# A change to a kernel

A Trainium2 kernel in raw Bass. Each change is traced through the code before it is run; then its result is given, and at the end why.

## The inputs

From the reference program:

~~~python
D_MODEL = 1024
BATCH = 1
SEQ = 256
DEPTH = 1
HG_HEADS = 8
HG_KEY_DIM = 128
HG_VAL_DIM = D_MODEL // HG_HEADS
HG_KEY = HG_HEADS * HG_KEY_DIM
HG_VAL = HG_HEADS * HG_VAL_DIM
HG_CHUNK = 64
SG_GROUPS = 8
SG_GROUP_DIM = 64
SG_WIDTH = SG_GROUPS * SG_GROUP_DIM
SG_CHUNK = 128
FFN_HIDDEN = ((8 * D_MODEL // 3 + 255) // 256) * 256
PLE_DIM = 256
EPS = 1e-6
IN_SPLITS = (HG_KEY, HG_KEY, HG_KEY, HG_VAL, HG_VAL, SG_WIDTH, SG_WIDTH, D_MODEL, D_MODEL)
N_IN = HG_KEY * 3 + HG_VAL * 2 + SG_WIDTH * 2 + D_MODEL * 2
HEAD_DIM_A = 64
N_HEADS_A = 8
WIDTH_A = N_HEADS_A * HEAD_DIM_A
DILATED_BRANCHES = ((128, 1), (512, 4), (2048, 16))
N_HEADS_B = 8
QK_NOPE_DIM = 64
QK_ROPE_DIM = 32
V_HEAD_DIM = 64
QK_HEAD_DIM_B = QK_NOPE_DIM + QK_ROPE_DIM
Q_LORA_RANK = 768
KV_LORA_RANK = 256
WIDTH_B = N_HEADS_B * V_HEAD_DIM
ROPE_THETA = 10000.0
MIX_WIDTH = WIDTH_A + WIDTH_B
D_FF = 4 * D_MODEL
REL_BUCKETS = 32
REL_MAX_DIST = 2048
Q_BLOCK = 128
IN_WIDTH = sum(IN_SPLITS_2)
def setup_inputs(seed=0):
    out = dict(first_inputs(seed))
    for name, value in second_inputs(seed + 1).items():
        if name != "x":
            out[name + "_2"] = value
    return out
def setup_inputs(seed=0):
    import zlib
    import numpy as np
    out = dict(_drawn_inputs(seed))
    spreads = {}
    factors = {'sg_ln_b': 5.306,
     'norm_mix_g_2': 5.322,
     'qnorm_a_g_2': 8.0,
     'knorm_a_g_2': 8.0,
     'cq_norm_g_2': 8.0,
     'ckv_norm_g_2': 8.0,
     'qnorm_b_g_2': 8.0,
     'knorm_b_g_2': 8.0,
     'norm_ffn_g_2': 5.669}
    for name, (base, spread) in spreads.items():
        noise = np.random.default_rng([zlib.crc32(name.encode()), seed]).standard_normal(out[name].shape)
        drawn = base * np.exp(spread * noise) if base else spread * noise
        out[name] = __import__('jax').numpy.asarray(drawn.astype(out[name].dtype))
    for name, factor in factors.items():
        out[name] = (out[name] * factor).astype(out[name].dtype)
    return out
~~~

## The kernel

This version passes the check below. Parts that the changes do not touch are left out, as marked.

~~~python
from contextlib import ExitStack
import numpy as np
import concourse.bass as bass
from concourse import mybir
F32 = mybir.dt.float32
F32R = mybir.dt.float32r
I32 = mybir.dt.int32
ALU = mybir.AluOpType
ACT = mybir.ActivationFunctionType
AX = mybir.AxisListType.X
P = 128
T = 256
D = 1024
DT = D // P
UNIT = 2048
RING = 3
SLOTS = 4
HEADS = 8
FFN = 2816
FFN2 = 4096
EPS = 1e-6
# ... lines 22 to 28 left out
PAIRS1 = FFN // 256
U_PG = U_F1 + 3 * PAIRS1
U_CQ = U_PG + 4
U_CKV, U_QA, U_KR, U_KA = U_CQ + 3, U_CQ + 4, U_CQ + 6, U_CQ + 7
U_VA, U_UK, U_UQ = U_CQ + 9, U_CQ + 11, U_CQ + 12
# ... lines 34 to 62 left out
def banks_of(u):
    if u in (U_WB, U_WB + 1, U_PLE) or U_UK <= u:
        return ()
    if U_F1 <= u < U_PG:
# ... lines 67 to 71 left out
    before, count = [], [0] * RING
    for u in range(UNITS):
        before.append(tuple(count))
        for b in banks_of(u):
            count[b] += 1
    return before
# ... lines 78 to 93 stand in the diff
    return (u - U_Q[0]) // 6 * 4 + (u - U_Q[0]) % 6 - 2
def before(kind, stage):
    stages = list(SIGNALS[kind])
    return sum(SIGNALS[kind][s] for s in stages[:stages.index(stage)])
def hgrn_schedule():
    steps = {}
    for g, first in enumerate((10, 18)):
        for lv in range(9):
            steps.setdefault(first + lv, []).append(("level", g, lv))
# ... lines 103 to 108 left out
def build_blocks(nc, w, xT, pT, par, cst, lvl, sgw, sgb, lnr, rel, oneh, maskb, pos, out):
    scratch = nc.dram_tensor("bias_scratch", [HEADS, 512], F32, kind="Internal").ap()
    ctx = ExitStack()
    with ctx:
# ... lines 113 to 115 left out
        def sem(name):
            if name not in sems:
                sems[name] = ctx.enter_context(nc.semaphore(name))
            return sems[name]
        whi = sb("whi", [P, SLOTS, UNIT], F32R)
        with nc.sbuf_tensor("raw", [P, SLOTS, UNIT], F32) as raw:
            pass
        wlo = sb("wlo", [P, SLOTS, UNIT], F32R)
        xh = sb("xh", [P, 20, T], F32R)
        xl = sb("xl", [P, 20, T], F32R)
# ... lines 126 to 131 left out
        rx = sb("rx", [P, 2, P])
        bcs = sb("bcs", [P, T])
        nt = sb("nt", [P, 4, 32])
        eps_s = sb("eps_s", [P, 4])
        rtok = sb("rtok", [P, len(NORMS), 4])
        gqk = sb("gqk", [P, 1])
        half_s = sb("half_s", [P, 4])
        nti = sb("nti", [P, 32], I32)
        rs = sb("rs", [P, 32])
        ps = [ctx.enter_context(nc.psum_tensor(f"ps{b}", [P, 512], F32)) for b in range(8)]
        def view(at, tiles, inner=T):
            return work[:, at * T:(at + tiles) * T].rearrange("p (n t) -> p n t", t=inner)
        def col(name, k=0, a=0, b=P):
            return par_s[a:b, PAR[name] + k:PAR[name] + k + 1]
        def two(ap):
            return ap.rearrange("p (a t) -> p a t", a=2)
        def alternating(pair, level, first, start=0, tokens=4 * T):
# ... lines 149 to 152 left out
        ident = cst_s[:, C_ID:C_ID + P]
# ... lines 154 to 158 left out
        sgw_s, sgb_s = view(64, 4, P), view(68, 2, P)
        vn = view(28, 4, 512)
        bout = view(84, 4)
        G = []
        for g in range(2):
            a = 28 * g
            G.append(dict(q=view(a, 4), Q=(view(a + 4, 4), view(a + 8, 4)),
                          K=(view(a + 12, 4), view(a + 16, 4)), F=(view(a + 20, 4), view(a + 24, 4)),
                          ksum=view(56 + 8 * g, 4), Kc=view(68 - 8 * g, 4),
                          S=work[:, (56 + 8 * g) * T:(64 + 8 * g) * T].rearrange("p (s h t) -> p s h t", s=2, t=T)))
        zi = view(72, 8, D)
        t1 = view(80, 4, 512)
        ga, zg, gb = view(4, 8), view(12, 8), view(20, 8)
        sqo = [view(56, 4), view(52, 4)]
        rxo = view(32, 8, P)
# ... lines 174 to 179 stand in the diff
        silu = work[:, 72 * T:74 * T]
        hid = [view(74, 2), view(76, 2), view(78, 2)]
        gated = work[:, 32 * T:34 * T]
        sgate = view(74, 4, 512)
        gtmp = work[:, 78 * T:80 * T]
        bias = view(0, 8)
        qa, ka = view(8, 4), view(12, 4)
        sqA, kxA = view(16, 8), view(16, 4, 512)
        va, vb = view(24, 4, 512), view(28, 4, 512)
        bcs2, rxc = view(56, 2), view(58, 2, P)
        c8, sqc, yc = view(32, 8), view(48, 8), view(64, 8)
        qb, kb, qsw, sqq, sqk = view(48, 8), view(56, 8), view(64, 8), view(72, 8), view(32, 8)
        kxB = view(32, 6, 96)
        ms, rh = (nt[:, 2 * i:2 * i + 2, :].rearrange("p a n -> p (a n)") for i in range(2))
# ... lines 194 to 206 left out
        def _(sp):
# ... lines 208 to 213 left out
            for u in range(1, UNITS):
                if u >= SLOTS:
                    sp.wait_ge(sem("unit_used"), u + 1 - SLOTS)
                sp.dma_start(raw[:, u % SLOTS, :], w[stored(u)]).then_inc(sem(f"raw_in{u % SLOTS}"), 16)
# ... lines 218 to 222 left out
        def _(pool):
# ... lines 224 to 229 left out
            nc.gpsimd.memset(half_s[:, :], -0.5).then_inc(sem("half"), 1)
            pool.wait_ge(sem("half"), 1)
            def token_factors(n):
                pool.wait_ge(sem("eps_added"), n + 1)
                w = 4 if NORMS[n] == "c" else 2
                nc.gpsimd.tensor_tensor(rtok[:, n, 0:w], eps_s[:, 0:w], half_s[:, 0:w], ALU.pow).then_inc(sem("rtok"), 1)
            token_factors(0)
            pool.wait_ge(sem("norm_stats"), before("st", "o") + 1)
            pool.dma_start(pT_s, pT).then_inc(sem("p_in"), 16)
            def residual(name, k):
                t = slice(2 * k, 2 * k + 2)
                pool.wait_ge(sem(name + "_y"), k + 1)
                nc.gpsimd.tensor_tensor(x[:, t, :], x[:, t, :], tmp2[:, t, :], ALU.add).then_inc(sem(name + "_xp"), 1)
            token_factors(1)
# ... lines 244 to 255 stand in the diff
            pool.wait_ge(sem("bvec"), 1)
            pool.dma_start(scratch, bvec[0:HEADS, 0, :]).then_inc(sem("scr_out"), 16)
# ... lines 258 to 265 stand in the diff
                nc.gpsimd.tensor_tensor(rh[:, a:a + n], ms[:, a:a + n], half_s[:, 0:1].broadcast_to([P, n]), ALU.pow)\
                    .then_inc(sem(name + "_fac"), 1)
                pool.wait_ge(sem(name + "_fac"), 1)
            def rotate(j):
                pool.wait_ge(sem("uq_ev"), j + 1)
                q_, w_ = qb[64:96, 2 * j:2 * j + 2, :], qsw[64:96, 2 * j:2 * j + 2, :]
# ... lines 272 to 274 left out
                nc.gpsimd.tensor_tensor(q_, q_, w_, ALU.add).then_inc(sem("q_rot"), 1)
                pool.wait_ge(sem("q_rot"), j + 1)
            head_factors("sa", 0, 32)
            pool.wait_ge(sem("rope"), 1)
            head_factors("sk", 32, 16)
            for j in range(4):
                rotate(j)
# ... lines 282 to 288 stand in the diff
            def split_hi(u):
                slot = u % SLOTS
                act.wait_ge(sem(f"raw_in{slot}"), 16 * (u // SLOTS + (slot > 0)))
                A(whi[:, slot, :], raw[:, slot, :], ACT.Copy).then_inc(sem("hi_ready"), 1)
            def ahead(u):
                if u + RING < UNITS:
                    split_hi(u + RING)
            def filled(u):
                act.wait_ge(sem("unit_used"), u + 1)
            def evac(u, outs, func, b=None, **kw):
                b = u % RING if b is None else b
                src = two(ps[b][:, :]) if len(outs.shape) == 3 else ps[b][:, :]
                return A(outs, src, func, **kw).then_inc(sem(f"evac{b}"), 1)
# ... lines 302 to 307 left out
            def gained_hi(name, gain, dst, k):
                for t in (2 * k, 2 * k + 1):
                    ins = A(xh[:, dst + t, :], x[:, t, :], ACT.Copy, scale=col(gain, t))
                ins.then_inc(sem("act_hi"), 1)
            def activated(u, dst, func, source=None, last=True, **kw):
                act.wait_ge(sem(f"evac{u % RING}"), FILLS[u][u % RING] + 1)
                ins = A(dst, dst if source is None else source, func, **kw)
                if last:
                    ins.then_inc(sem("z_act"), 1)
            def bc_copy(name):
                act.wait_ge(sem("norm_bc"), before("bc", name) + 1)
                A(bcs[:, :], ps[7][:, T:2 * T], ACT.Copy).then_inc(sem("norm_bcs"), 1)
# ... lines 320 to 323 left out
            for half in range(2):
                cols = slice(half * UNIT // 2, (half + 1) * UNIT // 2)
                act.wait_ge(sem(f"raw_half{half}"), 16)
                A(whi[:, 0, cols], raw[:, 0, cols], ACT.Copy).then_inc(sem(("first_hi", "hi_ready")[half]), 1)
# ... lines 328 to 331 left out
            for k in range(2):
                A(sq1[:, 4 * k:4 * k + 4, :], x[:, 4 * k:4 * k + 4, :], ACT.Square).then_inc(sem("norm_sq"), 1)
# ... lines 334 to 339 left out
            act.wait_ge(sem("rtok"), 1)
# ... lines 341 to 348 left out
            def both_ways(g, lv):
# ... lines 350 to 354 left out
                A(kc, alternating(G[g]["K"], lv, 0), ACT.Copy).then_inc(sem("Kc"), 1)
            def hgrn_act(kind, g, lv):
                H = G[g]
                if kind == "level" and (g, lv) == (1, 1):
                    both_ways(g, lv)
                if kind == "level" and lv in (0, 8):
                    act.wait_ge(sem(f"lv_mm{g}"), lv + 1)
                    for s in range(2):
                        cols = (s if lv == 0 else 1 - s) * P
                        A(H["S"][:, s, :, cols:cols + P], ps[3 + 2 * g + s][:, :].rearrange("p (h t) -> p h t", h=4),
                          ACT.Copy).then_inc(sem(f"lv_copy{g}"), 1)
                if kind == "pv":
                    act.wait_ge(sem(f"pv_mm{g}"), 1)
                    for s in range(2):
                        src = ps[3 + 2 * g + s][:, :].rearrange("p (h t) -> p h t", h=2)
                        A(H["q"][:, 2 * s:2 * s + 2, :], src, ACT.Copy)
                        A(sqo[g][:, 2 * s:2 * s + 2, :], src, ACT.Square).then_inc(sem(f"o_sq{g}"), 1)
            for u in range(4, 32):
# ... lines 373 to 376 left out
                if u < U_ZI:
                    g, r = divmod(u - 4, 6)
                    part, m = divmod(r, 2)
                    H = G[g]
                    if part == 0:
                        activated(u, H["q"][:, 2 * m:2 * m + 2, :], ACT.Silu)
                    else:
# ... lines 384 to 386 left out
                        A(K_, K_, ACT.Sigmoid, scale=-1.0).then_inc(sem("z_k"), 1)
                        act.wait_ge(sem("lb"), 1)
                        act.wait_ge(sem("z_k"), k_index(u) + 1)
                        for h in (2 * m, 2 * m + 1):
# ... lines 391 to 393 left out
                            ins = A(H["K"][part - 1][:, h, :], H["K"][part - 1][:, h, :], ACT.Copy, scale=lb[:, 2, c:c + 1])
                        ins.then_inc(sem("gates"), 1)
# ... lines 396 to 407 left out
                if u == 7:
                    act.wait_ge(sem("b_out"), 1)
                    A(xh[:, 16:20, :], bout, ACT.Copy).then_inc(sem("b_hi"), 1)
                if u == U_GB + 1:
                    split_x("a", afull, 8, 2, 1)
            def merged_hi(m):
                act.wait_ge(sem("act_y"), before("y", "m") + m + 1)
                A(xh[:, 2 * m:2 * m + 2, :], merged[:, 2 * m:2 * m + 2, :], ACT.Copy).then_inc(sem("act_hi"), 1)
# ... lines 416 to 422 left out
            for m in range(4):
                u = U_WOUT + m
                filled(u)
                A(sq2[:, 2 * m:2 * m + 2, :], two(ps[u % RING][:, :]), ACT.Square).then_inc(sem("mix_sq"), 1)
                for t in range(2):
                    ins = A(mix[:, 2 * m + t, :], ps[u % RING][:, t * T:(t + 1) * T], ACT.Copy, scale=col("mix_post", 2 * m + t))
                ins.then_inc(sem(f"evac{u % RING}"), 1)
                ahead(u)
                if m == 1:
                    act.wait_ge(sem("p_in"), 16)
                    A(xh[:, 16:18, :], pT_s, ACT.Copy).then_inc(sem("p_hi"), 1)
            for k in range(4):
# ... lines 435 to 439 left out
                A(sq3[:, 2 * k:2 * k + 2, :], x[:, 2 * k:2 * k + 2, :], ACT.Square).then_inc(sem("norm_sq"), 1)
            ahead(U_PLE)
            filled(U_PLE)
            for b in range(4):
                A(plx[:, 2 * b:2 * b + 2, :], two(ps[3 + b][:, :]), ACT.Copy).then_inc(sem("ple_copy"), 1)
# ... lines 445 to 447 left out
            def hidden_hi(j, hidden_name, tile, slot_h):
                act.wait_ge(sem(hidden_name + "_y"), j + 1)
                A(xh[:, tile:tile + 2, :], hid[slot_h], ACT.Copy).then_inc(sem(hidden_name + "_hi"), 1)
            split_hi(U_F1 + RING)
            split_hi(U_F1 + 1 + RING)
            bc_copy("n3")
            silu_pair(0)
            hidden_hi(0, "hid", 0, 0)
            for j in range(1, PAIRS1):
# ... lines 457 to 459 left out
                split_hi(u + 1 + RING)
                hidden_hi(j, "hid", 2 * (j % 2), j % 2)
                split_hi(u + 2 + RING)
            for b in range(4):
                if b < 3:
# ... lines 465 to 480 stand in the diff
                filled(u)
                evac(u, sgate[:, m % 2, :], ACT.Sigmoid)
                if m < 3:
                    ahead(u)
                act.wait_ge(sem("pg_x"), m + 1)
                gained_hi("n5", "mix2", 8, m)
                A(sq3[:, 2 * m:2 * m + 2, :], x[:, 2 * m:2 * m + 2, :], ACT.Square).then_inc(sem("norm_sq"), 1)
            ahead(U_PG + 3)
            def evacuated(u):
                act.wait_ge(sem(f"evac{u % RING}"), FILLS[u][u % RING] + 1)
            def latents_sq(m):
                evacuated(U_CQ + m)
                A(sqc[:, 2 * m:2 * m + 2, :], c8[:, 2 * m:2 * m + 2, :], ACT.Square).then_inc(sem("c_sq"), 1)
# ... lines 494 to 497 left out
            def latents_hi(i):
                k = LATENTS[i]
                act.wait_ge(sem("act_y"), before("y", "c") + i + 1)
                A(xh[:, 2 * k:2 * k + 2, :], yc[:, 2 * k:2 * k + 2, :], ACT.Copy).then_inc(sem("act_hi"), 1)
# ... lines 502 to 508 left out
            act.wait_ge(sem("norm_bc"), before("bc", "c") + 1)
            A(bcs2[:, :, :], two(ps[7][:, :]), ACT.Copy).then_inc(sem("norm_bcs"), 1)
# ... lines 511 to 524 left out
            act.wait_ge(sem(f"evac{U_KR % RING}"), FILLS[U_KR][U_KR % RING] + 1)
            act.wait_ge(sem("act_lo"), before("lo", "c") + 4)
            A(sqk[64:96, :, :], kr[64:96, 0:1, :].broadcast_to([32, HEADS, T]), ACT.Square).then_inc(sem("kr_sq"), 1)
# ... lines 528 to 537 left out
            def softmax_exp(p):
                act.wait_ge(sem("head_max"), p + 1)
                for hh in range(2):
                    for s in range(2):
                        sl = slice(0, P) if s == 0 else slice(P, 384)
                        k = 2 * hh + s
                        A(probs[:, 2 * (p % 2) + hh, sl], probs[:, 2 * (p % 2) + hh, sl], ACT.Exp,
                          bias=smx[:, p % 2, 1, k:k + 1], accum_out=smx[:, p % 2, 2, k:k + 1]).then_inc(sem("head_exp"), 1)
            def probs_copy(p):
                act.wait_ge(sem("head_tr"), p + 1)
                for hh in range(2):
                    A(probsT[:, 2 * (p % 2) + hh, :], ps[5 + hh][:, 0:384], ACT.Copy).then_inc(sem("head_trc"), 1)
            def heads_hi(p):
                act.wait_ge(sem("head_pv"), p + 1)
                A(xh[:, 8 + p, :], ps[7][:, 0:T], ACT.Copy).then_inc(sem("head_mh"), 1)
            def keys_evac(j):
# ... lines 554 to 558 left out
                hs = slice(2 * j, 2 * j + 2)
                A(sqk[0:64, hs, :], src, ACT.Square)
                A(kb[0:64, hs, :], src, ACT.Copy, scale=col("kb", 0, 0, 64)).then_inc(sem("uk_ev"), 1)
            def queries_evac(j):
# ... lines 563 to 565 left out
                    filled(U_UQ + 2)
                b = j % RING
                src = ps[b][0:96, :].rearrange("p (h t) -> p h t", h=2)
                hs = slice(2 * j, 2 * j + 2)
                A(qsw[64:96, hs, :], ps[b][96:128, :].rearrange("p (h t) -> p h t", h=2), ACT.Copy)
                A(sqq[0:96, hs, :], src, ACT.Square)
# ... lines 572 to 578 stand in the diff
                keys_evac(j)
            ahead(U_VA + 1)
            probs_copy(0)
            softmax_exp(1)
            ahead(U_UK)
            heads_hi(0)
# ... lines 585 to 603 left out
            for m in range(4):
                act.wait_ge(sem("wo_x"), 4 + m + 1)
                gained_hi("n6", "ffn2", 0, m)
                A(sq3[:, 2 * m:2 * m + 2, :], x[:, 2 * m:2 * m + 2, :], ACT.Square).then_inc(sem("norm_sq"), 1)
            ahead(U_WO + 3)
            def relu_pair(j, u, bank):
                act.wait_ge(sem("unit_used"), u + 1)
# ... lines 611 to 624 left out
        def _(dve):
            V = nc.vector
            chained = [0]
            def count(ins):
                chained[0] += 1
                ins.then_inc(sem("dve_chain"), 1)
            def link(ins):
                count(ins)
                dve.wait_ge(sem("dve_chain"), chained[0])
            def split_lo(u):
                slot = u % SLOTS
# ... lines 636 to 641 left out
            def evacuated(u):
                b = u % RING
                dve.wait_ge(sem(f"evac{b}"), FILLS[u][b] + 1)
# ... lines 645 to 654 left out
            def norm_factors(name, n, w=2):
                dve.wait_ge(sem("norm_stats"), before("st", name) + 1)
                V.tensor_scalar(eps_s[:, 0:w], ps[7][:, 0:w], EPS, None, ALU.add).then_inc(sem("eps_added"), 1)
                dve.wait_ge(sem("rtok"), n + 1)
                V.tensor_copy((rx if w == 2 else rxc)[:, :, :], rtok[:, n, 0:w].unsqueeze(2).broadcast_to([P, w, P])).then_inc(sem("norm_factors"), 1)
            def fold(sq):
                for n in (4, 2, 1):
                    ins = V.tensor_tensor(sq[:, 0:n, :], sq[:, 0:n, :], sq[:, n:2 * n, :], ALU.add)
                    if n > 1:
                        link(ins)
                ins.then_inc(sem("folded"), 1)
            def fold_pair(sq, k):
                if k:
                    link(V.tensor_tensor(sq[:, 0:2, :], sq[:, 0:2, :], sq[:, 2 * k:2 * k + 2, :], ALU.add))
                if k == 3:
                    V.tensor_tensor(sq[:, 0, :], sq[:, 0, :], sq[:, 1, :], ALU.add).then_inc(sem("folded"), 1)
            def gained_lo(name, gain, dst, k):
                dve.wait_ge(sem("act_hi"), before("hi", name) + k + 1)
                for t in (2 * k, 2 * k + 1):
                    ins = V.scalar_tensor_tensor(xl[:, dst + t, :], x[:, t, :], col(gain, t), xh[:, dst + t, :].bitcast(F32),
                                                 ALU.mult, ALU.subtract)
                ins.then_inc(sem("act_lo"), 1)
            def factors_by_tile(n):
                return bcs[:, :].unsqueeze(1).broadcast_to([P, n, T])
            def scaled(u, dst):
                dve.wait_ge(sem("unit_used"), u + 1)
                V.tensor_tensor(dst, two(ps[u % RING][:, :]), factors_by_tile(2), ALU.mult).then_inc(sem(f"evac{u % RING}"), 1)
# ... lines 682 to 702 left out
            dve.wait_ge(sem("norm_sq"), 2)
# ... lines 704 to 740 left out
            def tree_update(g, lv):
                H = G[g]
# ... lines 743 to 756 left out
            def hgrn_dve(kind, g, lv):
                H = G[g]
# ... lines 759 to 777 left out
            for u in range(2, 32):
# ... lines 779 to 815 left out
                    dve.wait_ge(sem("norm_stats"), before("st", "o") + 1)
                    rsqrt(ps[7][:, 0:16], rs[:, 0:16], 16)
                    V.tensor_copy(rxo, rs[:, 0:16].unsqueeze(2).broadcast_to([P, 16, P])).then_inc(sem("norm_factors"), 1)
                if u == U_GB + 1:
                    for h in range(HEADS):
                        if h % 2 == 0:
                            dve.wait_ge(sem("norm_bc"), before("bc", "o") + h // 2 + 1)
# ... lines 823 to 829 left out
                if u == 7:
                    dve.wait_ge(sem("b_hi"), 1)
                    V.tensor_tensor(xl[:, 16:20, :], bout, xh[:, 16:20, :].bitcast(F32), ALU.subtract).then_inc(sem("b_lo"), 1)
            def merged_lo(k):
                dve.wait_ge(sem("act_hi"), before("hi", "m") + k + 1)
                V.tensor_tensor(xl[:, 2 * k:2 * k + 2, :], merged[:, 2 * k:2 * k + 2, :],
                                xh[:, 2 * k:2 * k + 2, :].bitcast(F32), ALU.subtract).then_inc(sem("act_lo"), 1)
            activated(U_GB + 3)
            for n in range(2):
                u = U_WB + n
                dve.wait_ge(sem("unit_used"), u + 1)
                for b in range(2):
                    t = slice(4 * n + 2 * b, 4 * n + 2 * b + 2)
                    V.tensor_tensor(mtmp[:, t, :], gb[:, t, :], two(ps[3 + 2 * n + b][:, :]), ALU.mult).then_inc(sem("gated_b"), 1)
                ahead(u)
            dve.wait_ge(sem("gated_b"), 4)
            for m in range(4):
# ... lines 847 to 850 left out
                dve.wait_ge(sem("unit_used"), u + 1)
                V.tensor_tensor(ga[:, t, :], ga[:, t, :], two(ps[u % RING][:, :]), ALU.mult).then_inc(sem(f"evac{u % RING}"), 1)
                evacuated(u)
                V.tensor_tensor(merged[:, t, :], mtmp[:, t, :], ga[:, t, :], ALU.add).then_inc(sem("act_y"), 1)
# ... lines 855 to 860 left out
            for m in range(4):
                dve.wait_ge(sem("mix_sq"), m + 1)
                fold_pair(sq2, m)
                if m == 2:
                    dve.wait_ge(sem("p_hi"), 1)
                    V.tensor_tensor(xl[:, 16:18, :], pT_s, xh[:, 16:18, :].bitcast(F32), ALU.subtract).then_inc(sem("p_lo"), 1)
# ... lines 867 to 871 left out
            dve.wait_ge(sem("norm_bc"), before("bc", "n2") + 1)
            fac = ps[7][:, T:2 * T].unsqueeze(1).broadcast_to([P, 2, T])
            for k in range(4):
                t = slice(2 * k, 2 * k + 2)
                V.tensor_tensor(tmp2[:, t, :], mix[:, t, :], fac, ALU.mult).then_inc(sem("n2_y"), 1)
                if k == 0:
                    dve.wait_ge(sem("n2_y"), 1)
                    V.tensor_tensor(x[:, t, :], x[:, t, :], tmp2[:, t, :], ALU.add).then_inc(sem("n2_x"), 1)
# ... lines 880 to 884 left out
            for k in range(4):
                dve.wait_ge(sem("norm_sq"), before("sq", "n3") + k + 1)
                fold_pair(sq3, k)
            ahead(U_PLE)
            def gate_scaled(j, u, bank):
                dve.wait_ge(sem("unit_used"), u + 1)
                if not isinstance(j, int) or j >= 1:
                    dve.wait_ge(sem("gated"), j)
                V.tensor_tensor(two(silu), two(ps[bank][:, :]), factors_by_tile(2), ALU.mult).then_inc(sem("gate_r"), 1)
            def hidden(j, slot_h, u_up, bank):
# ... lines 895 to 897 left out
                V.tensor_tensor(two(gated), two(silu), factors_by_tile(2), ALU.mult).then_inc(sem("gated"), 1)
                dve.wait_ge(sem("unit_used"), u_up + 1)
# ... lines 900 to 902 left out
                V.tensor_tensor(hid[slot_h], two(gated), two(ps[bank][:, :]), ALU.mult).then_inc(sem("hid_y"), 1)
# ... lines 904 to 910 left out
            dve.wait_ge(sem("norm_bcs"), before("bcs", "n3") + 1)
# ... lines 912 to 915 left out
            for j in range(1, PAIRS1):
                u = U_F1 + 3 * j - 1
                gate_scaled(j, u, u % RING)
                split_lo(u + RING)
                split_lo(u + 1 + RING)
                hidden(j, j % 2, u + 1, (u + 1) % RING)
                hidden_lo(j, j % 2, "hid", 0)
                split_lo(u + 2 + RING)
            def x_lo(k):
# ... lines 925 to 950 stand in the diff
                    gained_lo("n5", "mix2", 8, m - 1)
                evacuated(u)
                if m:
                    dve.wait_ge(sem("pg_x"), m)
                link(V.tensor_tensor(two(gtmp),
                                     two(sgate[:, m % 2, :]), plx[:, 2 * m:2 * m + 2, :], ALU.mult))
                V.tensor_tensor(x[:, 2 * m:2 * m + 2, :], x[:, 2 * m:2 * m + 2, :],
                                two(gtmp), ALU.add).then_inc(sem("pg_x"), 1)
# ... lines 959 to 963 left out
            gained_lo("n5", "mix2", 8, 3)
            dve.wait_ge(sem("bv_mm"), 1)
            V.tensor_copy(bvec[0:HEADS, 0, :], ps[3][0:HEADS, :]).then_inc(sem("bvec"), 1)
            for k in range(4):
                dve.wait_ge(sem("norm_sq"), before("sq", "n5") + k + 1)
# ... lines 969 to 975 stand in the diff
                if width:
                    V.tensor_scalar(ms[:, a:a + n], src, float(width), float(width * EPS), ALU.mult, ALU.add).then_inc(sem(name + "_eps"), 1)
                else:
                    V.tensor_scalar(ms[:, a:a + n], src, EPS, None, ALU.add).then_inc(sem(name + "_eps"), 1)
            def logits_row(p):
# ... lines 981 to 983 left out
                if p >= 4:
                    dve.wait_ge(sem(f"sq{p - 4}_fac"), 1)
# ... lines 986 to 1009 left out
            def heads_lo(p):
                dve.wait_ge(sem("head_mh"), p + 1)
                V.tensor_tensor(xl[:, 8 + p, :], ps[7][:, 0:T], xh[:, 8 + p, :].bitcast(F32), ALU.subtract)\
# ... lines 1013 to 1017 left out
            dve.wait_ge(sem("norm_bcs"), before("bcs", "n5") + 1)
            for m in range(4):
                scaled(U_CQ + m, c8[:, 2 * m:2 * m + 2, :])
                dve.wait_ge(sem("c_sq"), m + 1)
                if m in (1, 2):
                    link(V.tensor_tensor(sqc[:, 0:2, :], sqc[:, 0:2, :], sqc[:, 2 * m:2 * m + 2, :], ALU.add))
                if m >= 2:
# ... lines 1025 to 1031 stand in the diff
                k = LATENTS[i]
                for t in (2 * k, 2 * k + 1):
                    gain = col("cq", t) if t < 6 else col("ckv", t - 6)
                    ins = V.scalar_tensor_tensor(yc[:, t, :], c8[:, t, :], gain, bcs2[:, t // 6, :], ALU.mult, ALU.mult)
                    if t % 2:
                        ins.then_inc(sem("act_y"), 1)
                    else:
                        count(ins)
            def latents_lo(i):
                k = LATENTS[i]
                dve.wait_ge(sem("act_hi"), before("hi", "c") + i + 1)
                V.tensor_tensor(xl[:, 2 * k:2 * k + 2, :], yc[:, 2 * k:2 * k + 2, :], xh[:, 2 * k:2 * k + 2, :].bitcast(F32),
# ... lines 1044 to 1056 left out
            V.tensor_tensor(k_, ps[U_KR % RING][64:96, 0:T], bcs[64:96, :], ALU.mult).then_inc(sem(f"evac{U_KR % RING}"), 1)
# ... lines 1058 to 1060 left out
            V.tensor_tensor(gqk[:, :], col("qa"), col("ka"), ALU.mult).then_inc(sem("red"), 1)
# ... lines 1062 to 1085 left out
            V.tensor_scalar(sink[64:96, 0, :], sink[64:96, 0, :], col("kb_swap", 0, 64, 96), sgn, ALU.mult, ALU.mult).then_inc(sem("rope"), 1)
# ... lines 1087 to 1096 left out
            V.tensor_scalar(ms2[:, :, 8:16], st2[:, :, 8:16], EPS, None, ALU.add).then_inc(sem("sa_eps"), 1)
# ... lines 1098 to 1102 left out
            for b in range(2):
                dve.wait_ge(sem("sa_bc"), b + 1)
                V.scalar_tensor_tensor(ka[:, 2 * b:2 * b + 2, :], ka[:, 2 * b:2 * b + 2, :], gqk[:, 0:1],
                                       two(ps[3 + b][:, :]), ALU.mult, ALU.mult).then_inc(sem("ka_n"), 1)
# ... lines 1107 to 1151 left out
            dve.wait_ge(sem("unit_used"), U_WO + 1)
# ... lines 1153 to 1160 left out
            dve.wait_ge(sem("unit_used"), U_WO + 2)
# ... lines 1162 to 1174 left out
            for m, bank in enumerate((2, 1, 0, 3)):
                if m % 2 == 0:
                    dve.wait_ge(sem("wo_bank"), m // 2 + 1)
                else:
                    dve.wait_ge(sem("unit_used"), U_WO + 3 + m // 2)
# ... lines 1180 to 1184 left out
            def relu_square(j, slot_h, slot):
# ... lines 1186 to 1188 left out
                V.tensor_tensor(hid[slot_h], two(silu),
                                two(ps[slot][:, :]), ALU.mult).then_inc(sem("hid2_y"), 1)
# ... lines 1191 to 1193 left out
            dve.wait_ge(sem("norm_sq"), before("sq", "n6") + 4)
            fold(sq3)
            for j in range(1, PAIRS2):
                u0 = U_F2 + 2 * j - 1
                ahead(u0)
                relu_square(j, j % 3, u0 % RING)
# ... lines 1200 to 1206 stand in the diff
            for b in range(4):
                if b < 3:
                    dve.wait_ge(sem("out_bank"), b + 1)
                else:
                    dve.wait_ge(sem("unit_used"), UNITS)
                link(V.tensor_tensor(tmp2[:, 2 * b:2 * b + 2, :], two(ps[3 + b][:, :]), factors_by_tile(2), ALU.mult))
                V.tensor_tensor(x[:, 2 * b:2 * b + 2, :], x[:, 2 * b:2 * b + 2, :], tmp2[:, 2 * b:2 * b + 2, :],
                                ALU.add).then_inc(sem("out_ready"), 1)
        @block.tensor
        def _(pe):
            mm = nc.tensor.matmul
            def mm3(out, slot, at, tile, start, stop, width=P, skip=False):
                hi = whi[:, slot, at:at + width]
                mm(out, hi, xh[:, tile, :], start=start, stop=False, skip_group_check=skip)
                mm(out, hi, xl[:, tile, :], start=False, stop=False, skip_group_check=skip)
# ... lines 1222 to 1224 left out
            def bank_free(u, b):
                if FILLS[u][b]:
                    pe.wait_ge(sem(f"evac{b}"), FILLS[u][b])
            def used(ins):
                ins.then_inc(sem("unit_used"), 1)
# ... lines 1230 to 1252 left out
            def token_major(u0, base, x_name=None, between=None, inside=None):
                for n in range(2):
# ... lines 1255 to 1259 left out
                    for s in range(2):
                        o = ps[(u0 + s) % RING][:, :]
                        for k in range(4):
# ... lines 1263 to 1265 left out
                            xs = slice(s * P, (s + 1) * P)
                            wc = slice(512 * k, 512 * k + 512)
                            first, end = n == 0 and k == 0, n == 1 and k == 3
# ... lines 1269 to 1276 left out
            def idle_products(bank, n):
                for _ in range(n):
                    mm(ps[bank][:, P:2 * P], ident, ident, start=True, stop=True)
            def norm_stats(name, sq):
                pe.wait_ge(sem("folded"), list(FOLDED).index(name) + 1)
                for s in range(2):
                    last = mm(ps[7][:, s:s + 1], sq[:, 0, s * P:(s + 1) * P], mean_col(MEAN_D), start=True, stop=True)
                last.then_inc(sem("norm_stats"), 1)
            def norm_bc(name):
                pe.wait_ge(sem("norm_factors"), before("rx", name) + 1)
                for s in range(2):
                    last = mm(ps[7][:, T + s * P:T + (s + 1) * P], rx[:, s, :], ident, start=True, stop=True)
                last.then_inc(sem("norm_bc"), 1)
            def first_products(half):
                pairs = [(s, 2 * half + k) for s in range(2) for k in range(2)]
                o = [ps[(U_ZV + s) % RING][:, :] for s in range(2)]
                xs = [slice(s * P, (s + 1) * P) for s in range(2)]
# ... lines 1294 to 1307 left out
            for s in range(2):
                o = ps[(U_ZV + s) % RING][:, :]
                for k in range(4):
                    if s == 0 and k % 2 == 0:
                        pe.wait_ge(sem("act_lo"), before("lo", "n1") + 3 + k // 2)
                    xs = slice(s * P, (s + 1) * P)
                    wc = slice(512 * k, 512 * k + 512)
# ... lines 1315 to 1332 left out
            def hgrn_pe(kind, g, lv):
                H = G[g]
# ... lines 1335 to 1361 left out
                if kind == "pv":
                    pe.wait_ge(sem(f"lv_copy{g}"), 4)
                    for h in range(4):
                        for s in range(2):
                            hh = 4 * g + h
                            if h == 0 and s == 0:
                                for uu in (U_ZI + 1, U_ZI + 3):
                                    for v in (uu - 1, uu):
                                        pe.wait_ge(sem(f"evac{v % RING}"), FILLS[v][v % RING] + 1)
# ... lines 1371 to 1373 left out
            for u in range(U_ZU, U_WB):
# ... lines 1375 to 1387 left out
                if u == U_GB:
# ... lines 1389 to 1394 left out
                    last.then_inc(sem("norm_stats"), 1)
                if u == U_GB + 1:
                    pe.wait_ge(sem("norm_factors"), before("rx", "o") + 1)
                    for h in range(HEADS):
                        for s in range(2):
                            last = mm(ps[3 + h // 2][:, (h % 2) * T + s * P:(h % 2) * T + (s + 1) * P], rxo[:, 2 * h + s, :],
                                      ident, start=True, stop=True)
                        if h % 2:
                            last.then_inc(sem("norm_bc"), 1)
# ... lines 1404 to 1430 left out
            def last_down(slot, base, signal):
                for b in range(4):
                    for m in (2 * b, 2 * b + 1):
                        for kk in range(2):
                            last = mm3(ps[3 + b][:, (m % 2) * T:(m % 2 + 1) * T], slot, (8 * kk + m) * P, base + kk,
                                       False, kk == 1, skip=True)
                    if b < 3:
                        last.then_inc(sem(signal), 1)
                    else:
                        used(last)
            def down(slot, base, first):
                for kk in range(2):
                    for m in range(DT):
                        start = first and kk == 0 and m % 2 == 0
# ... lines 1445 to 1450 stand in the diff
                        between()
                    for k in range(8):
                        last = mm3(ps[u % RING][:, m * T:(m + 1) * T], u % SLOTS, (8 * m + k) * P, base + k, k == 0, k == 7)
                return last
            first_unit(U_F1, 8, "n3")
            two_tiles(U_F1 + 1, 8)
            norm_stats("n3", sq3)
            def ffn1_step(j, u):
                first = j == 1
                pe.wait_ge(sem("lo_ready"), u + 1)
                if not first:
                    pe.wait_ge(sem("gate_r"), j)
                used(pair_tiles(u, 8, between=(lambda: norm_bc("n3")) if first else None))
                pe.wait_ge(sem("lo_ready"), u + 2)
                if first:
                    pe.wait_ge(sem("gate_r"), 1)
                else:
                    pe.wait_ge(sem("hid_y"), j)
                used(pair_tiles(u + 1, 8))
                pe.wait_ge(sem("lo_ready"), u + 3)
# ... lines 1471 to 1487 stand in the diff
                else:
                    two_tiles(U_PG + m, 0)
                if m == 2:
                    pe.wait_ge(sem("rel_in"), 16)
                    pe.wait_ge(sem("oneh_in"), 16)
                    mm(ps[3][0:HEADS, :], rel_s[0:33, 0, 0:HEADS], oneh_s[0:33, 0, :], start=True, stop=True)\
                        .then_inc(sem("bv_mm"), 1)
            def latent_stats():
                pe.wait_ge(sem("c_folded"), 2)
                pe.wait_ge(sem("norm_bcs"), before("bcs", "n5") + 1)
                for which, t, c in ((MEAN_CQ, 0, 0), (MEAN_CKV, 6, 2)):
                    for s in range(2):
                        last = mm(ps[7][:, c + s:c + s + 1], sqc[:, t, s * P:(s + 1) * P], mean_col(which), start=True, stop=True)
                last.then_inc(sem("norm_stats"), 1)
            def latent_bc():
                pe.wait_ge(sem("norm_factors"), before("rx", "c") + 1)
                for c in range(4):
                    last = mm(ps[7][:, c * P:(c + 1) * P], rxc[:, c, :], ident, start=True, stop=True)
                last.then_inc(sem("norm_bc"), 1)
# ... lines 1507 to 1515 left out
            def dilated_bc():
                pe.wait_ge(sem("sa_kx"), 1)
                for j in range(4):
                    for s in range(2):
                        last = mm(ps[3 + j // 2][:, (j % 2) * T + s * P:(j % 2) * T + (s + 1) * P], kxA[:, s, j * P:(j + 1) * P],
                                  ident, start=True, stop=True)
# ... lines 1522 to 1524 left out
            two_tiles(U_CQ + 1, 8, between=lambda: norm_stats("n5", sq3))
            two_tiles(U_CQ + 2, 8, between=lambda: norm_bc("n5"))
# ... lines 1527 to 1537 left out
            for s in range(2):
                b = (u + 1 + s) % RING
                bank_free(u, b)
                for k in range(2):
                    xs = slice(s * P, (s + 1) * P)
                    wc = slice(1024 + 512 * k, 1536 + 512 * k)
# ... lines 1544 to 1580 left out
            def pv(p):
# ... lines 1582 to 1587 left out
                elif 2 <= p < 6:
                    pe.wait_ge(sem(f"sq{p - 2}_eps"), 1)
# ... lines 1590 to 1745 left out
def _weights(a):
    f = lambda n: np.asarray(a[n], np.float32) if a[n].ndim == 2 else np.asarray(a[n][0], np.float32)
    w = f("w_in")
    q, ff, fb, zi, zg, zu, zv, ga, gb = np.split(w, np.cumsum([1024] * 5 + [512] * 2 + [1024]), axis=1)
# ... lines 1750 to 1754 left out
    gate, up, down = f("w_gate"), f("w_up"), f("w_down")
# ... lines 1756 to 1762 left out
    qa, ka, va, cq, ckv, kr = np.split(w2, np.cumsum([512, 512, 512, 768, 256]), axis=1)
# ... lines 1764 to 1840 left out
~~~

## The check

Each version is built for the chip and then run in the instruction-level simulator with its race detector on. The run must end, and the outputs must be finite and agree with the reference within bounds. A version can fail by a data race, a semaphore race, a deadlock, NaN or inf, wrong values, a read of memory that it has not written, or a refusal by the build. The simulator fills memory that was never written with NaN and refuses most reads of bytes that still belong to an earlier tile.

## Change 1, to the kernel above

~~~diff
--- before.py
+++ after.py
@@ -78,16 +78,17 @@
 FILLS = fill_counts()
 SIGNALS = {
     "sq": dict(n1=2, n3=4, n4=4, n5=4, n6=4),
-    "st": dict(n1=1, o=1, n2=1, n3=1, n4=1, n5=1, c=1, n6=1),
-    "rx": dict(n1=1, o=1, n2=1, n3=1, n4=1, n5=1, c=1, n6=1),
-    "bc": dict(n1=1, o=4, n2=1, n3=1, n4=1, n5=1, c=1, n6=1),
+    "st": dict(n1=1, o=1, n2=1, n3=1, n5=1, c=1, n6=1),
+    "rx": dict(n1=1, o=1, n2=1, n3=1, n5=1, c=1, n6=1),
+    "bc": dict(n1=1, o=4, n2=1, n3=1, n5=1, c=1, n6=1),
     "bcs": dict(n1=1, n3=1, n5=1, c=1, n6=1),
     "y": dict(a=2, m=4, c=4),
     "hi": dict(n1=4, a=2, m=4, n3=4, ff=4, n5=4, c=4, n6=4),
     "lo": dict(n1=4, a=2, m=4, n3=4, ff=4, n5=4, c=4, n6=4),
 }
-FOLDED = ("n1", "n2", "n3", "n4", "n5", "n6")
-NORMS = ("n1", "n2", "n3", "n4", "n5", "c", "n6")
+FOLDED = ("n1", "n2", "n3", "n5", "n6")
+NORMS = ("n1", "n2", "n3", "n5", "c", "n6")
+TURNED = (3, 4, 7, 0)
 def z_index(u):
     return u - U_ZU if u < U_ZI else u - U_ZU - 4
 def k_index(u):
@@ -174,6 +175,8 @@
         afull = view(40, 8)
         merged, mtmp = view(48, 8), view(56, 8)
         mix, sq2, tmp2 = view(0, 8), view(8, 8), view(16, 8)
+        ytok, ysq, diag = view(0, 8, D), view(8, 8, 512), view(16, 1, P)
+        ffsum, ffvar, fffac = nt[:, 0, 0:4], nt[:, 1, 0:2], nt[:, 2, 0:2]
         sq3 = view(24, 8)
         plx = view(56, 8)
         pT_s = view(80, 2)
@@ -244,12 +247,11 @@
             for k in range(1, 4):
                 residual("n2", k)
             token_factors(2)
-            token_factors(3)
-            for k in range(1, 4):
-                residual("ff", k)
+            for t in range(2):
+                pool.wait_ge(sem("ff_eps"), t + 1)
+                nc.gpsimd.tensor_tensor(fffac[:, t:t + 1], ffvar[:, t:t + 1], half_s[:, 0:1], ALU.pow).then_inc(sem("ff_fac"), 1)
             pool.wait_ge(sem("p_lo"), 1)
-            pool.wait_ge(sem("ff_x"), 1)
-            pool.wait_ge(sem("ff_xp"), 3)
+            pool.wait_ge(sem("ff_x"), 8)
             pool.dma_start(oneh_s[0:33, 0, :], oneh).then_inc(sem("oneh_in"), 16)
             pool.wait_ge(sem("rel_one"), 1)
             pool.dma_start(rel_s[0:32, 0, 0:HEADS], rel).then_inc(sem("rel_in"), 16)
@@ -258,8 +260,8 @@
             pool.wait_ge(sem("scr_out"), 16)
             pool.dma_start(bias[:, :, :], bass.AP(scratch.tensor, 0, [[1, P], [512, HEADS], [1, T]])).then_inc(sem("bias_in"), 16)
             pool.dma_start(ang[64:96, 0, :].bitcast(I32), pos[0:1, :].broadcast_to([32, T])).then_inc(sem("pos_in"), 16)
+            token_factors(3)
             token_factors(4)
-            token_factors(5)
             pool.dma_start(maskb_s[:, 0, :], maskb).then_inc(sem("maskb_in"), 16)
             def head_factors(name, a, n):
                 pool.wait_ge(sem(name + "_eps"), 1)
@@ -282,7 +284,7 @@
                 head_factors(f"sq{j}", 48 + 4 * j, 4)
             for s in ("bias_in", "pos_in", "maskb_in"):
                 pool.wait_ge(sem(s), 16)
-            token_factors(6)
+            token_factors(5)
         @block.scalar
         def _(act):
             A = nc.scalar.activation
@@ -465,16 +467,10 @@
                     act.wait_ge(sem("ff_bank"), b + 1)
                 else:
                     filled(U_PG - 1)
-                A(sq2[:, 2 * b:2 * b + 2, :], two(ps[3 + b][:, :]), ACT.Square).then_inc(sem("norm_sq"), 1)
-                for t in range(2):
-                    ins = A(mix[:, 2 * b + t, :], ps[3 + b][:, t * T:(t + 1) * T], ACT.Copy, scale=col("ffn_post", 2 * b + t))
-                ins.then_inc(sem("ff_copy"), 1)
+                A(ysq[:, b, :], ps[3 + b][:, :], ACT.Square, accum_out=ffsum[:, b:b + 1]).then_inc(sem("norm_sq"), 1)
             ahead(U_PG - 1)
             for k in range(4):
-                if k == 0:
-                    act.wait_ge(sem("ff_x"), 1)
-                else:
-                    act.wait_ge(sem("ff_xp"), k)
+                act.wait_ge(sem("ff_x"), 2 * k + 2)
                 A(xh[:, 2 * k:2 * k + 2, :], x[:, 2 * k:2 * k + 2, :], ACT.Copy).then_inc(sem("act_hi"), 1)
             for m in range(4):
                 u = U_PG + m
@@ -572,7 +568,7 @@
                 A(qb[0:96, hs, :], src, ACT.Copy, scale=col("qb", 0, 0, 96)).then_inc(sem("uq_ev"), 1)
             filled(U_VA + 1)
             for s in range(2):
-                evac(U_VA + s, va[:, s, :], ACT.Copy, scale=rtok[:, 4, s:s + 1])
+                evac(U_VA + s, va[:, s, :], ACT.Copy, scale=rtok[:, 3, s:s + 1])
             keys_evac(0)
             softmax_exp(0)
             for j in range(1, 4):
@@ -925,26 +921,38 @@
                 dve.wait_ge(sem("act_hi"), before("hi", "ff") + k + 1)
                 V.tensor_tensor(xl[:, 2 * k:2 * k + 2, :], x[:, 2 * k:2 * k + 2, :], xh[:, 2 * k:2 * k + 2, :].bitcast(F32),
                                 ALU.subtract).then_inc(sem("act_lo"), 1)
+            def token_copy(b):
+                dve.wait_ge(sem("norm_sq"), before("sq", "n4") + b + 1)
+                V.tensor_copy(ytok[:, b // 2, (b % 2) * 512:(b % 2 + 1) * 512], ps[3 + b][:, :]).then_inc(sem("ff_copy"), 1)
+            def token_mean(t):
+                dve.wait_ge(sem("norm_sq"), before("sq", "n4") + 2 * t + 2)
+                link(V.tensor_tensor(ffvar[:, t:t + 1], ffsum[:, 2 * t:2 * t + 1], ffsum[:, 2 * t + 1:2 * t + 2], ALU.add))
+                V.tensor_scalar(ffvar[:, t:t + 1], ffvar[:, t:t + 1], 1.0 / D, EPS, ALU.mult, ALU.add).then_inc(sem("ff_eps"), 1)
+            def token_diag(t):
+                dve.wait_ge(sem("ff_fac"), t + 1)
+                V.tensor_scalar(diag[:, t, :], ident, fffac[:, t:t + 1], None, ALU.mult).then_inc(sem("ff_diag"), 1)
+            def token_residual(m):
+                if m % 2 == 0:
+                    dve.wait_ge(sem("ff_turned"), m // 2 + 1)
+                V.scalar_tensor_tensor(x[:, m, :], ps[TURNED[m // 2]][:, (m % 2) * T:(m % 2 + 1) * T], col("ffn_post", m),
+                                       x[:, m, :], ALU.mult, ALU.add).then_inc(sem("ff_x"), 1)
+            token_copy(0)
+            token_mean(0)
+            token_copy(1)
+            token_diag(0)
+            token_copy(2)
+            token_mean(1)
+            token_copy(3)
+            token_diag(1)
             for k in range(4):
-                dve.wait_ge(sem("norm_sq"), before("sq", "n4") + k + 1)
-                fold_pair(sq2, k)
-            norm_factors("n4", 3)
-            dve.wait_ge(sem("norm_bc"), before("bc", "n4") + 1)
-            for k in range(4):
-                t = slice(2 * k, 2 * k + 2)
-                dve.wait_ge(sem("ff_copy"), k + 1)
-                V.tensor_tensor(tmp2[:, t, :], mix[:, t, :], fac, ALU.mult).then_inc(sem("ff_y"), 1)
-                if k == 0:
-                    dve.wait_ge(sem("ff_y"), 1)
-                    V.tensor_tensor(x[:, t, :], x[:, t, :], tmp2[:, t, :], ALU.add).then_inc(sem("ff_x"), 1)
-                if k >= 2:
-                    x_lo(k - 2)
-            x_lo(2)
+                token_residual(2 * k)
+                token_residual(2 * k + 1)
+                if k:
+                    x_lo(k - 1)
             x_lo(3)
             ahead(U_PG - 1)
             dve.wait_ge(sem("ple_copy"), 4)
-            dve.wait_ge(sem("ff_x"), 1)
-            dve.wait_ge(sem("ff_xp"), 3)
+            dve.wait_ge(sem("ff_x"), 8)
             for m in range(4):
                 u = U_PG + m
                 if m:
@@ -969,7 +977,7 @@
                 fold_pair(sq3, k)
             ahead(U_PG + 3)
             ahead(U_CQ)
-            norm_factors("n5", 4)
+            norm_factors("n5", 3)
             ahead(U_CQ + 1)
             redn = [0]
             def factor_input(name, src, a, n, width):
@@ -1025,7 +1033,7 @@
                     t = 0 if m == 2 else 6
                     V.tensor_tensor(sqc[:, t, :], sqc[:, t, :], sqc[:, t + 1, :], ALU.add).then_inc(sem("c_folded"), 1)
                     ahead(U_CQ + m)
-            norm_factors("c", 5, 4)
+            norm_factors("c", 4, 4)
             def scaled_heads(m):
                 scaled((U_QA, U_QA + 1, U_KA, U_KA + 1)[m], (qa if m < 2 else ka)[:, 2 * (m % 2):2 * (m % 2) + 2, :])
             def latents(i):
@@ -1200,7 +1208,7 @@
                 hidden_lo(j, j % 3, "hid2", 8)
                 ahead(u0 + 1)
                 if j == PAIRS2 - 3:
-                    norm_factors("n6", 6)
+                    norm_factors("n6", 5)
             dve.wait_ge(sem("norm_bcs"), before("bcs", "n6") + 1)
             link(V.tensor_tensor(bcs[:, :], bcs[:, :], bcs[:, :], ALU.mult))
             dve.wait_ge(sem("wo_x"), 8)
@@ -1445,6 +1453,13 @@
                         last = mm3(ps[3 + m // 2][:, (m % 2) * T:(m % 2 + 1) * T], slot, (8 * kk + m) * P, base + kk,
                                    start, False, skip=True)
                 return last
+            def token_down(slot, base, s, c, kk, first, end):
+                xs = slice(s * P, (s + 1) * P)
+                wc = slice(1024 * kk + 512 * c, 1024 * kk + 512 * c + 512)
+                o = ps[3 + 2 * s + c][:, :]
+                mm(o, xh[:, base + kk, xs], whi[:, slot, wc], start=first, stop=False, skip_group_check=True)
+                mm(o, xl[:, base + kk, xs], whi[:, slot, wc], start=False, stop=False, skip_group_check=True)
+                return mm(o, xh[:, base + kk, xs], wlo[:, slot, wc], start=False, stop=end, skip_group_check=True)
             def pair_tiles(u, base, between=None):
                 for m in range(2):
                     if between and m:
@@ -1471,17 +1486,38 @@
                 pe.wait_ge(sem("hid_lo"), j)
                 if first:
                     pe.wait_ge(sem("ple_copy"), 4)
-                used(down((u + 2) % SLOTS, 2 * ((j - 1) % 2), first))
+                for kk in range(2):
+                    for s in range(2):
+                        for c in range(2):
+                            last = token_down((u + 2) % SLOTS, 2 * ((j - 1) % 2), s, c, kk, first and kk == 0, False)
+                used(last)
             for j in range(1, PAIRS1):
                 ffn1_step(j, U_F1 + 3 * j - 1)
             arrived(U_PG - 1)
             pe.wait_ge(sem("hid_lo"), PAIRS1)
-            last_down((U_PG - 1) % SLOTS, 2 * ((PAIRS1 - 1) % 2), "ff_bank")
-            idle_products(0, 14)
-            norm_stats("n4", sq2)
-            idle_products(0, 5)
-            norm_bc("n4")
-            idle_products(0, 9)
+            for s in range(2):
+                for c in range(2):
+                    for kk in range(2):
+                        last = token_down((U_PG - 1) % SLOTS, 2 * ((PAIRS1 - 1) % 2), s, c, kk, False, kk == 1)
+                    if 2 * s + c < 3:
+                        last.then_inc(sem("ff_bank"), 1)
+                    else:
+                        used(last)
+            def turned(s, m):
+                return mm(ps[TURNED[m // 2]][:, (m % 2) * T + s * P:(m % 2) * T + (s + 1) * P], ytok[:, s, m * P:(m + 1) * P],
+                          diag[:, s, :], start=True, stop=True)
+            pe.wait_ge(sem("ff_copy"), 2)
+            pe.wait_ge(sem("ff_diag"), 1)
+            for m in range(8):
+                turned(0, m)
+            idle_products(2, 5)
+            pe.wait_ge(sem("ff_copy"), 4)
+            pe.wait_ge(sem("ff_diag"), 2)
+            for m in range(8):
+                last = turned(1, m)
+                if m % 2:
+                    last.then_inc(sem("ff_turned"), 1)
+            idle_products(2, 6)
             for m in range(4):
                 if m == 0:
                     first_unit(U_PG, 0, "ff")
~~~

### Trace

1. The diff, hunk by hunk.
- Constants: `n4` leaves `st`, `rx`, `bc`, `FOLDED` and `NORMS` but stays in `sq` (4). `TURNED = (3, 4, 7, 0)` is added.
- Views: `ytok` is work 0..8T as [P,2,1024], `ysq` 8T..16T as [P,4,512], `diag` 16T..17T as [P,2,128]. `ffsum`, `ffvar`, `fffac` are columns of `nt`.
- Pool: the n4 factors and three `ff` residuals give way to two `pow` ops on `ff_eps`/`ff_fac`; later indices drop by one.
- ACT: squares each bank with `accum_out`; x copies wait on `ff_x`; `rtok[:, 3]` feeds `va`.
- DVE: copies, means, diagonals, residuals; index shifts for n5, c, n6.
- PE: `token_down` replaces `down` and `last_down` in the first FFN; `turned` products; idle products move to bank 2.

2. Counts of the shared semaphores. `norm_stats`, `norm_factors`, `norm_bc`, `folded`, `eps_added` and `rtok` each lose exactly one increment, since `fold_pair(sq2, k)`, `norm_factors("n4", 3)`, `norm_stats("n4", sq2)` and `norm_bc("n4")` are gone from this stage. `NORMS` is now n1=0, n2=1, n3=2, n5=3, c=4, n6=5. DVE calls 3, 4, 5 for n5, c, n6; Pool calls `token_factors(3)`, `(4)`, `(5)` in that order. `NORMS[4] == "c"` gives width 4, matching `norm_factors("c", 4, 4)`. `norm_sq` still gets four increments here: 6 before, 10 after, so n5 waits from 11. The `va` scale needs n5's factors, column 3. Consistent.

3. Weight orientation. The old product takes columns `(8 * kk + m) * P`; the new one takes `1024 * kk + 512 * c`, the same bytes grouped as four tiles. The output is xh[hidden, tokens]^T times W[hidden, 512 features], so [128 tokens, 512 features] in bank `3 + 2s + c`. All three terms (xh·whi, xl·whi, xh·wlo) are present. For kk=1, c=1 the slice is 1536..2048, within UNIT.

4. Accumulation flags. At j=1, kk=0 the first product on each of banks 3..6 has start=True and covers all 512 columns and 128 partitions. Later products have start=False; the last unit ends with `kk == 1`. No second group opens in these banks meanwhile, so the whole-bank clear of the bits, as the Trainium skill's PSUM page describes it, hurts nothing. The wait on `ple_copy` 4 before the first is kept.

5. Last unit against readers. For (s,c) = (0,0), (0,1), (1,0), `ff_bank` rises after both kk; (1,1) raises `unit_used`. ACT reads bank 3+b after `ff_bank` b+1, or `filled(U_PG - 1)` for b=3. DVE `token_copy(b)` waits for `norm_sq` 6+b+1, so DVE touches a bank only when ACT has finished it. No two engines share one.

6. Statistics. `ffsum[:, b]` holds the square sum of 512 features for token half b//2. `token_mean(0)` waits for `norm_sq` 8 and adds columns 0 and 1; `token_mean(1)` waits for 10 and adds 2 and 3. The add is followed by `link`, so the in-place `1.0 / D, EPS` step reads settled data. Pool waits for `ff_eps` t+1 and raises to `half_s` = -0.5. `fffac` is written before `token_diag` reads it, by `ff_fac` t+1. Pool operands are all in SBUF.

7. Does `nt` still hold live data? `ms` and `rh` alias it. Printed `ms`/`rh` traffic is in the second block: DVE writes `ms` after its own `ffsum` reads, and Pool writes `rh` after an `_eps` increment that follows `token_diag` on DVE. The body of `rsqrt`, used at stage o, is left out; that stage precedes the FFN by many cross-engine waits.

8. Work space. `ytok` takes mix's place, last read by DVE for `tmp2` in n2. `ysq` takes sq2's place, whose n2 statistics PE read before `norm_bc("n2")`. `diag` lies under tmp2 tile 0, which only the DVE k=0 addition read; Pool's n2 residuals read tiles 2..7. `plx` 56..64, hid 74..80, silu 72 and gated 32 do not overlap. Can the later bias DMA into 0..8T catch `ytok` unread? Pool waits for `ff_x` 8, which follows `ff_turned` 4 and so every `turned`.

9. Turned products. PE waits for `ff_copy` 2 and `ff_diag` 1, then writes token half 0 to banks 3, 4, 7, 0. Banks 3 and 4 were read by ACT, then DVE, before `ff_copy` 2; ACT and DVE may still be on 5 and 6, which are untouched. For s=1 it waits for 4 and 2. Output = ytok[tokens, 128 features]^T @ diag = y[feature, token]·factor. Each product starts and stops alone; a start clears bits, not data, so the s=0 columns survive. Operands are fp32 SBUF, like `rx` and `ident`.

10. Bank 7: earlier contents are the n3 statistics and broadcast. The broadcast was copied to `bcs` before DVE's gate work, and PE has since passed `gate_r`. Next write is `norm_stats("n5", sq3)`, gated by `folded`, which DVE raises after the residuals. Closed.

11. Is bank 0 free, and is it protected afterwards? Gate units from j=1 on run at `U_F1 + 3 * j - 1`, so these share one ring bank. U_F1 itself is on a left-out line; in any residue the last ring reads are `gate_r`/`hid_y` of j=10, and `hid_lo` 11 comes after `hid_y` 11 on DVE. So bank 0 is idle when `turned` writes it. Afterwards the ring counters do not cover DVE's reads of tiles 6 and 7.

12. That protection can come from `first_unit(U_PG, 0, "ff")`, whose body is left out. If units count 2+2+12+16+2+4+4+1 before U_F1, it is 43, giving U_PG = 76 on bank 1 and U_PG+1 on bank 2; bank 0 returns at U_PG+2. The first unit reads all eight xl tiles, including those of `x_lo(3)`, which DVE issues after `token_residual(7)`. Moving the idle products from bank 0 to bank 2 agrees with this count: bank 2 is exactly the one free of turned data, last read for the first up unit. Closed on that reckoning.

13. DVE residuals. m=0 waits for `ff_turned` 1, raised at turned(1,1); PE is then in bank 4 while DVE reads bank 3. m=2 waits for 2, m=4 for 3 (bank 7), m=6 for 4 (bank 0). One PSUM input, one SBUF tensor, a [P,1] gain `ffn_post`: legal. ACT's x copy k waits for `ff_x` 2k+2; `x_lo(k-1)` waits for `act_hi`, which supplies the tile order on DVE too.

14. Cycle check. DVE: copy 0 needs `norm_sq` 7, mean 0 needs 8, diag 0 needs Pool's `ff_fac` 1, which needs only `ff_eps` 1. ACT squares need only PE's last unit. PE then waits on DVE, and DVE's residuals on PE after `token_diag(1)`. ACT's x copies come after `ahead(U_PG - 1)`, whose slot was released by an earlier unit. No loop.

15. Removed waits: `ff_y`, `ff_xp` and the old `ff_copy` waits. Pool, ACT and DVE uses in print are all replaced by `ff_x`; `ff_x` reaches 8. Four semaphores are new and two vanish; the total cannot be formed.

16. Weighing. No fault follows from the printed lines. The riskiest new access is DVE's late read of bank 0 beside the ring units, closed by the xl tiles of `x_lo(3)` that PE needs before it reaches bank 0 again. The forecast is a pass, with remaining doubt in left-out waits and the unit numbering.

Verdict before the run: it passes the check (chance of passing: 86 in 100).

### Result

The version passed the check. It also gave the right result on a Trainium2 chip.

## Why change 1 passed

A near version failed with a data race:

~~~text
PsumBankConflict: PSUM bank conflict (core 0): Activation READ(ps3) and the earlier DVE READ(ps3) both use PSUM bank 3, partitions 0-31, and nothing orders them: the earlier instruction is DVE instruction #383 and engine Activation is only synchronized with DVE instructions through #381.
Prior Instruction I-2034 : DVE TensorCopy wait:S[ff_bank]>=1 out=[dt.float32@work_set:[[22528, 128], [1, 512]]] in=[dt.float32@ps3_set:[[512, 128], [1, 512]]]  update:S[ff_copy]++1
[cut]
~~~

From that version to this one:

~~~diff
--- before.py
+++ after.py
@@ -923,8 +923,5 @@
                                 ALU.subtract).then_inc(sem("act_lo"), 1)
             def token_copy(b):
-                if b < 3:
-                    dve.wait_ge(sem("ff_bank"), b + 1)
-                else:
-                    dve.wait_ge(sem("unit_used"), U_PG)
+                dve.wait_ge(sem("norm_sq"), before("sq", "n4") + b + 1)
                 V.tensor_copy(ytok[:, b // 2, (b % 2) * 512:(b % 2 + 1) * 512], ps[3 + b][:, :]).then_inc(sem("ff_copy"), 1)
             def token_mean(t):
@@ -941,10 +938,10 @@
                                        x[:, m, :], ALU.mult, ALU.add).then_inc(sem("ff_x"), 1)
             token_copy(0)
+            token_mean(0)
             token_copy(1)
-            token_mean(0)
+            token_diag(0)
             token_copy(2)
-            token_diag(0)
+            token_mean(1)
             token_copy(3)
-            token_mean(1)
             token_diag(1)
             for k in range(4):
~~~

The easiest place to break is the readout of banks 3 to 6. ACT runs `A(ysq[:, b, :], ps[3 + b][:, :], ACT.Square, ...)` and DVE runs `V.tensor_copy(ytok..., ps[3 + b][:, :])`, so two engines read each whole bank. In this version `token_copy` first waits for `norm_sq` at `before("sq", "n4") + b + 1`, which is 7, 8, 9 and 10. The Square of that same bank raises that count on completion, so DVE enters a bank only after ACT has left it.

The near version waited for `ff_bank` at `b + 1` (for b=3, `unit_used` at `U_PG`). ACT's Square waits for the same PE signal, so both readers were released together. The message shows this: DVE TensorCopy I-2034, `wait:S[ff_bank]>=1`, reads ps3 and updates `ff_copy`, and nothing orders it with an Activation read of ps3. The cut message does not print the Activation instruction; it is likely the Square for b=0.

The rule comes from the message, and the Trainium skill's PSUM page agrees: two engines on one bank and quadrant collide even when both only read. That page measured wrong data and an error status for such pairs on trn2. The near version on a chip: not run.

The trace in hindsight. The forecast was right. Step 5 decided it: DVE's copy of bank 3+b waits for `norm_sq` 6+b+1, the increment of ACT's Square on that bank, and the near version's message confirms that this wait is needed.

No step that carries the forecast is found false. Step 12 overstates one point: bank 2 is not the only ring bank free of turned data, since `TURNED = (3, 4, 7, 0)` leaves bank 1 free too. By the step's own count, bank 1 is where `U_PG` goes.

Step 12 rests on left-out lines: the body of `first_unit` and the unit numbering. Its reckoning gives 43 for `U_F1` and, with 11 pairs, 76 for `U_PG`, so bank 0 returns at `U_PG + 2`. Step 7 left the body of `rsqrt` open, step 15 the unprinted waits and the semaphore total. The pass, with a right result on the chip, shows no failure from any of these.

To carry over. When a change makes a second engine read a PSUM bank that another engine also reads, check that one reader waits for the other's completion signal, since a shared wait on the matmul's signal does not order the two reads.
